# Queue choice for the stores of the final dense pairs, and where the first deferred steps are issued around the first branch-A attention pass

A Trainium2 kernel in Tile, reviewed for correctness before it was run.

## The reference

~~~python
import jax, jax.numpy as jnp
from jax import lax
import numpy as np
D_MODEL = 1024
BATCH = 1
SEQ = 1024
DEPTH = 1
HD = 64
QBLK = 128
A_GROUPS = 3
A_HEADS = 8
A_PATTERNS = ((128, 1), (512, 4), (2048, 16))
A_QKV_W = A_GROUPS * A_HEADS * HD
BRANCH_W = A_HEADS * HD
B_HEADS = 8
B_KV = 2
NSA_CMP_BLK = 32
NSA_CMP_STRIDE = 16
NSA_CMP_HIDDEN = 256
NSA_SEL_BLK = 64
NSA_N_SEL = 16
NSA_WINDOW = 512
C_HEADS = 8
C_KV = 2
C_WINDOW = 128
N_BRANCH = 3
DEEPNORM_ALPHA = (2 * DEPTH) ** 0.25
DEEPNORM_BETA = (8 * DEPTH) ** -0.25
LN_EPS = 1e-5
NEG = -1e30
FORCE_SCORE = 1e4
ATTN_SCALE = HD ** -0.5
IN_WIDTHS = (A_QKV_W, A_QKV_W, A_QKV_W, BRANCH_W,
             B_HEADS * HD, B_KV * HD, B_KV * HD, B_KV * HD, B_KV * HD, B_KV * HD, B_KV * HD,
             BRANCH_W, B_HEADS * 3,
             C_HEADS * HD, C_KV * HD, C_KV * HD, BRANCH_W,
             N_BRANCH * D_MODEL)
IN_COLS = sum(IN_WIDTHS)
kernel_name = "hybrid_dilated_nsa_swa_gated_deepnorm"
def alibi_slopes(n):
    return 2.0 ** (-8.0 * jnp.arange(1, n + 1, dtype=jnp.float32) / n)
def layer_norm(x, g, b):
    xf = x.astype(jnp.float32)
    mu = jnp.mean(xf, axis=-1, keepdims=True)
    var = jnp.mean(jnp.square(xf - mu), axis=-1, keepdims=True)
    return ((xf - mu) * lax.rsqrt(var + LN_EPS) * g.astype(jnp.float32) + b.astype(jnp.float32)).astype(x.dtype)
def banded_attention(q, k, v, slopes, window, dist_scale, sinks=None):
    B, L, H, Dh = q.shape
    Hkv = k.shape[2]
    G = H // Hkv
    nblk = -(-L // QBLK)
    Lp = nblk * QBLK
    nb = -(-window // QBLK)
    pad = Lp - L
    qp = jnp.pad(q, ((0, 0), (0, pad), (0, 0), (0, 0))).reshape(B, nblk, QBLK, Hkv, G, Dh)
    kp = jnp.pad(k, ((0, 0), (nb * QBLK, pad), (0, 0), (0, 0))).reshape(B, nblk + nb, QBLK, Hkv, Dh)
    vp = jnp.pad(v, ((0, 0), (nb * QBLK, pad), (0, 0), (0, 0))).reshape(B, nblk + nb, QBLK, Hkv, Dh)
    kc = jnp.concatenate([kp[:, i:i + nblk] for i in range(nb + 1)], axis=2)
    vc = jnp.concatenate([vp[:, i:i + nblk] for i in range(nb + 1)], axis=2)
    C = (nb + 1) * QBLK
    qi = jnp.arange(QBLK)[:, None]
    ci = jnp.arange(C)[None, :]
    dist = qi - ci + nb * QBLK
    kpos = jnp.arange(nblk)[:, None, None] * QBLK + ci[None] - nb * QBLK
    valid = (dist >= 0)[None] & (dist <= window)[None] & (kpos >= 0)
    s = jnp.einsum('bnikgd,bnckd->bnkgic', qp.astype(jnp.float32), kc.astype(jnp.float32)) * ATTN_SCALE
    s = s - (slopes.reshape(Hkv, G)[:, :, None, None] * dist_scale) * dist.astype(jnp.float32)
    s = jnp.where(valid[None, :, None, None], s, NEG)
    lse = jax.nn.logsumexp(s, axis=-1)
    if sinks is not None:
        lse = jnp.logaddexp(lse, sinks.astype(jnp.float32).reshape(Hkv, G)[:, :, None])
    p = jnp.exp(s - lse[..., None])
    o = jnp.einsum('bnkgic,bnckd->bnikgd', p, vc.astype(jnp.float32))
    o = o.reshape(B, Lp, H, Dh)[:, :L].astype(q.dtype)
    lse = lse.transpose(0, 1, 4, 2, 3).reshape(B, Lp, H)[:, :L]
    return o, lse
def dilated_attention(q, k, v, slopes, window, dilation):
    B, S, H, Dh = q.shape
    r = dilation
    def fold(t):
        return t.reshape(B, S // r, r, t.shape[2], Dh).transpose(0, 2, 1, 3, 4).reshape(B * r, S // r, t.shape[2], Dh)
    o, lse = banded_attention(fold(q), fold(k), fold(v), slopes, window // r, r)
    o = o.reshape(B, r, S // r, H, Dh).transpose(0, 2, 1, 3, 4).reshape(B, S, H, Dh)
    lse = lse.reshape(B, r, S // r, H).transpose(0, 2, 1, 3).reshape(B, S, H)
    return o, lse
def nsa_compress(x, w1, w2, pos):
    B, S, Hkv, Dh = x.shape
    ch = x.reshape(B, S // NSA_CMP_STRIDE, NSA_CMP_STRIDE, Hkv, Dh)
    blocks = jnp.concatenate([ch[:, :-1], ch[:, 1:]], axis=2)
    blocks = blocks + pos[None, None, :, None, :]
    ncmp = blocks.shape[1]
    flat = blocks.transpose(0, 1, 3, 2, 4).reshape(B, ncmp, Hkv, NSA_CMP_BLK * Dh)
    return jax.nn.gelu(flat @ w1) @ w2
def nsa_compressed_and_selected(q, kc, vc, ks, vs, slopes):
    B, S, H, Dh = q.shape
    Hkv = ks.shape[2]
    G = H // Hkv
    ncmp = kc.shape[1]
    nsel = S // NSA_SEL_BLK
    n_pick = min(NSA_N_SEL, nsel)
    nblk = S // QBLK
    cmp_start = jnp.arange(ncmp) * NSA_CMP_STRIDE
    cmp_end = cmp_start + NSA_CMP_BLK - 1
    sel_start = jnp.arange(nsel) * NSA_SEL_BLK
    overlap = ((cmp_start[:, None] < sel_start[None, :] + NSA_SEL_BLK)
               & (cmp_start[:, None] + NSA_CMP_BLK > sel_start[None, :])).astype(jnp.float32)
    slopes_kg = slopes.reshape(Hkv, G)
    kcf = kc.astype(jnp.float32)
    vcf = vc.astype(jnp.float32)
    kT = ks.transpose(0, 2, 1, 3)
    vT = vs.transpose(0, 2, 1, 3)
    bidx = jnp.arange(B)[:, None, None, None]
    hidx = jnp.arange(Hkv)[None, :, None, None]
    jsel = jnp.arange(nsel)[None, :]
    qb = q.reshape(B, nblk, QBLK, Hkv, G, Dh).transpose(1, 0, 2, 3, 4, 5)
    def block(args):
        n, qn = args
        t = n * QBLK + jnp.arange(QBLK)
        qf = qn.astype(jnp.float32)
        s = jnp.einsum('bikgd,bjkd->bkgij', qf, kcf) * ATTN_SCALE
        dist = (t[:, None] - cmp_end[None, :]).astype(jnp.float32)
        valid = dist >= 0
        s = jnp.where(valid, s - slopes_kg[:, :, None, None] * dist, NEG)
        m = jnp.max(s, axis=-1, keepdims=True)
        e = jnp.where(valid, jnp.exp(s - m), 0.0)
        den = jnp.sum(e, axis=-1, keepdims=True)
        p = e / jnp.where(den > 0, den, 1.0)
        o_cmp = jnp.einsum('bkgij,bjkd->bikgd', p, vcf)
        imp = jnp.einsum('bkgij,js->bkis', p, overlap)
        cur = (t // NSA_SEL_BLK)[:, None]
        forced = (jsel == 0) | (jsel == cur) | (jsel == cur - 1)
        allowed = jsel <= cur
        score = jnp.where(forced, FORCE_SCORE, jnp.where(allowed, imp, -1.0))
        _, idx = lax.top_k(score, n_pick)
        pos = (idx[..., None] * NSA_SEL_BLK + jnp.arange(NSA_SEL_BLK)).reshape(B, Hkv, QBLK, n_pick * NSA_SEL_BLK)
        ksel = kT[bidx, hidx, pos].astype(jnp.float32)
        vsel = vT[bidx, hidx, pos].astype(jnp.float32)
        s2 = jnp.einsum('bikgd,bkitd->bkgit', qf, ksel) * ATTN_SCALE
        d2 = (t[None, None, :, None] - pos)[:, :, None]
        s2 = s2 - slopes_kg[None, :, :, None, None] * d2.astype(jnp.float32)
        s2 = jnp.where(d2 >= 0, s2, NEG)
        p2 = jax.nn.softmax(s2, axis=-1)
        o_sel = jnp.einsum('bkgit,bkitd->bikgd', p2, vsel)
        return o_cmp, o_sel
    o_cmp, o_sel = lax.map(block, (jnp.arange(nblk), qb))
    o_cmp = o_cmp.transpose(1, 0, 2, 3, 4, 5).reshape(B, S, H, Dh).astype(q.dtype)
    o_sel = o_sel.transpose(1, 0, 2, 3, 4, 5).reshape(B, S, H, Dh).astype(q.dtype)
    return o_cmp, o_sel
def setup_inputs(seed: int = 0) -> dict:
    key = jax.random.key(seed)
    ks = jax.random.split(key, 11)
    x = jax.random.normal(ks[0], (BATCH, SEQ, D_MODEL), jnp.float32)
    w_in = jax.random.normal(ks[1], (DEPTH, D_MODEL, IN_COLS), jnp.float32) * D_MODEL ** -0.5
    b_in = 0.02 * jax.random.normal(ks[2], (DEPTH, IN_COLS), jnp.float32)
    w_cmp1 = jax.random.normal(ks[3], (DEPTH, 2, NSA_CMP_BLK * HD, NSA_CMP_HIDDEN), jnp.float32) * (NSA_CMP_BLK * HD) ** -0.5
    w_cmp2 = jax.random.normal(ks[4], (DEPTH, 2, NSA_CMP_HIDDEN, HD), jnp.float32) * NSA_CMP_HIDDEN ** -0.5
    cmp_pos = 0.02 * jax.random.normal(ks[5], (DEPTH, 2, NSA_CMP_BLK, HD), jnp.float32)
    sinks = 0.5 * jax.random.normal(ks[6], (DEPTH, C_HEADS), jnp.float32)
    w_branch = jax.random.normal(ks[7], (DEPTH, N_BRANCH, BRANCH_W, D_MODEL), jnp.float32) * (BRANCH_W ** -0.5 * DEEPNORM_BETA)
    w_out = jax.random.normal(ks[8], (DEPTH, D_MODEL, D_MODEL), jnp.float32) * (D_MODEL ** -0.5 * DEEPNORM_BETA)
    ln_g = 1.0 + 0.02 * jax.random.normal(ks[9], (DEPTH, D_MODEL), jnp.float32)
    ln_b = 0.02 * jax.random.normal(ks[10], (DEPTH, D_MODEL), jnp.float32)
    return {"x": x, "w_in": w_in, "b_in": b_in, "w_cmp1": w_cmp1, "w_cmp2": w_cmp2,
            "cmp_pos": cmp_pos, "sinks": sinks, "w_branch": w_branch, "w_out": w_out,
            "ln_g": ln_g, "ln_b": ln_b}
def reference(x, w_in, b_in, w_cmp1, w_cmp2, cmp_pos, sinks, w_branch, w_out, ln_g, ln_b):
    B, S, _ = x.shape
    split_at = np.cumsum(IN_WIDTHS)[:-1].tolist()
    a_slopes = alibi_slopes(A_GROUPS * A_HEADS).reshape(A_GROUPS, A_HEADS)
    b_slopes = alibi_slopes(B_HEADS)
    c_slopes = alibi_slopes(C_HEADS)
    for l in range(DEPTH):
        h = x @ w_in[l] + b_in[l]
        (aq, ak, av, ag, bq, bck, bcv, bsk, bsv, bwk, bwv, bg, bgate,
         cq, ck, cv, cg, mg) = jnp.split(h, split_at, axis=-1)
        aq = aq.reshape(B, S, A_GROUPS, A_HEADS, HD)
        ak = ak.reshape(B, S, A_GROUPS, A_HEADS, HD)
        av = av.reshape(B, S, A_GROUPS, A_HEADS, HD)
        outs, lses = [], []
        for gi, (win, dil) in enumerate(A_PATTERNS):
            o, lse = dilated_attention(aq[:, :, gi], ak[:, :, gi], av[:, :, gi], a_slopes[gi], win, dil)
            outs.append(o)
            lses.append(lse)
        wts = jax.nn.softmax(jnp.stack(lses), axis=0)
        ya = jnp.sum(wts[..., None] * jnp.stack(outs).astype(jnp.float32), axis=0)
        ya = ya.reshape(B, S, BRANCH_W).astype(x.dtype) * jax.nn.silu(ag)
        bq4 = bq.reshape(B, S, B_HEADS, HD)
        kcmp = nsa_compress(bck.reshape(B, S, B_KV, HD), w_cmp1[l, 0], w_cmp2[l, 0], cmp_pos[l, 0])
        vcmp = nsa_compress(bcv.reshape(B, S, B_KV, HD), w_cmp1[l, 1], w_cmp2[l, 1], cmp_pos[l, 1])
        o_cmp, o_sel = nsa_compressed_and_selected(bq4, kcmp, vcmp, bsk.reshape(B, S, B_KV, HD),
                                                   bsv.reshape(B, S, B_KV, HD), b_slopes)
        o_win, _ = banded_attention(bq4, bwk.reshape(B, S, B_KV, HD), bwv.reshape(B, S, B_KV, HD),
                                    b_slopes, NSA_WINDOW - 1, 1)
        gts = jax.nn.sigmoid(bgate.reshape(B, S, B_HEADS, 3))
        yb = gts[..., 0:1] * o_cmp + gts[..., 1:2] * o_sel + gts[..., 2:3] * o_win
        yb = yb.reshape(B, S, BRANCH_W).astype(x.dtype) * jax.nn.silu(bg)
        o_c, _ = banded_attention(cq.reshape(B, S, C_HEADS, HD), ck.reshape(B, S, C_KV, HD),
                                  cv.reshape(B, S, C_KV, HD), c_slopes, C_WINDOW - 1, 1, sinks=sinks[l])
        yc = o_c.reshape(B, S, BRANCH_W).astype(x.dtype) * jax.nn.silu(cg)
        mg = jax.nn.sigmoid(mg.reshape(B, S, N_BRANCH, D_MODEL))
        merged = (mg[:, :, 0] * (ya @ w_branch[l, 0])
                  + mg[:, :, 1] * (yb @ w_branch[l, 1])
                  + mg[:, :, 2] * (yc @ w_branch[l, 2]))
        y = (merged @ w_out[l]).astype(x.dtype)
        x = layer_norm(DEEPNORM_ALPHA * x + y, ln_g[l], ln_b[l])
    return x
_drawn_inputs = setup_inputs
def setup_inputs(seed=0):
    import zlib
    import numpy as np
    out = dict(_drawn_inputs(seed))
    spreads = {}
    factors = {'b_in': 8.0, 'cmp_pos': 64.0, 'sinks': 23.617, 'ln_g': 8.107, 'ln_b': 8.315}
    for name, (base, spread) in spreads.items():
        noise = np.random.default_rng([zlib.crc32(name.encode()), seed]).standard_normal(out[name].shape)
        drawn = base * np.exp(spread * noise) if base else spread * noise
        out[name] = __import__('jax').numpy.asarray(drawn.astype(out[name].dtype))
    for name, factor in factors.items():
        out[name] = (out[name] * factor).astype(out[name].dtype)
    return out
~~~

## The kernel before

This version passed the check below.

Parts that the change does not touch are left out, as marked.

~~~python
from contextlib import ExitStack
import numpy as np
import concourse.bass as bass
import concourse.tile as tile
from concourse import mybir
from concourse._compat import with_exitstack
F32 = mybir.dt.float32
F32R = mybir.dt.float32r
AF = mybir.ActivationFunctionType
OP = mybir.AluOpType
PSUM = bass.MemoryType.PSUM
P = 128
S = 1024
D = 1024
KT = 8
NB = 8
BIG = 1.0e30
INIT = 3.0e38
ALPHA = 2.0 ** 0.25
EPS = 1e-5
SEL_W, CMP_W = 1024, 120
TILES = {}
# ... lines 23 to 41 left out
NT = _n
# ... lines 43 to 47 left out
    cols = np.zeros((NT, P), np.int64)
    i = np.arange(P)
    for key, n in TILES.items():
        if isinstance(key, str):
            cols[n] = at[key] + i
        elif key[0] in ("aq", "ak", "av"):
            cols[n] = at[key[0]] + 512 * key[2] + 128 * key[1] + i
        elif key[0] == "ag":
            cols[n] = at["ag"] + 128 * key[1] + i
        elif key[0] == "mg":
            cols[n] = at["mg"] + 1024 * key[1] + 128 * key[2] + i
        else:
            cols[n] = at[key[0]] + np.where(i < 64, 64 * key[1] + i, 64 * (key[1] + 4) + i - 64)
    return cols, at["bgate"] + np.arange(24)
def _constants():
    f = np.float32
    p = np.arange(P)[:, None]
    u = np.arange(SEL_W)[None, :]
    d = p + 896 - u
    sel = np.where(d >= 0, d, BIG).astype(f)
    v = np.arange(P)[None, :]
    far = np.where(v > p, p + 512 - v, BIG).astype(f)
    u = np.arange(CMP_W)[None, :]
    d = p - 16 * (u - 56) - 31
    cmp_ = np.where(d >= 0, d, BIG).astype(f)
    i, r = p % 32, p // 32
    v = np.arange(256)[None, :]
    d = i + 224 - v
    g1 = np.where((d >= 0) & (d <= 128), 4 * d, BIG).astype(f)
    g2 = np.where((d >= 0) & (d <= 512) & (d % 4 == 0), 4 * d, BIG).astype(f)
    d = 4 * i + r + 128 - v
    g0 = np.where((d >= 0) & (d <= 128), d, BIG).astype(f)
    d = p + 128 - v
    c = np.where((d >= 0) & (d <= 127), d, BIG).astype(f)
    ident = np.eye(P, dtype=f)
    rows = (p >= 31).astype(f)
    return np.concatenate([ident, rows, sel, far, cmp_, g1, g2, g0, c], axis=1)
C_ID, C_ROW, C_SEL = 0, 128, 129
C_A = C_SEL + SEL_W + P + CMP_W
C_C = C_A + 768
B_STRIP = SEL_W + P + CMP_W
NG, NH, NE, NPS = 22, 33, 4, 4
LAG_MID, LAG_BACK = 3.5, 2.0
NWOP = 9
C1, C2 = 2, 4
AHEAD, AHEAD_LAST, Y_FIRST = 2, 2, "b"
A_BR = dict(by_tile=1, wide=True)
C_BR = dict(by_tile=1)
NPR = 3
C_FIRST, B_FIRST = (2, 0), (5, 3)
A_FILL = {(0, 0): 3, (0, 1): 1, (0, 2): 2, (0, 3): 3, (0, 4): 3, (0, 5): 1, (0, 6): 1, (0, 7): 2, (3, 5): 1, (3, 7): 1}
A_FILL.update({(1 + i // 8, i % 8): 1 for i in range(14)})
NFIRST = 3
T_FILL = ((0, 1), (1, 1), (1, 1), (1, 2))
ORDER = {"c": ((0, 1, 2, 3), (4, 5, 6, 7)), "b": ((0, 1, 2, 3), (6, 7, 4, 5))}
@with_exitstack
def trunk(ctx: ExitStack, tc: tile.TileContext, xt, x, w, wg, bt, bv, bg, w1, w2, pos, sinks, wbr, wout,
          lng, lnb, const, out):
    nc = tc.nc
    a_slope = [float(2.0 ** (-8.0 * (i + 1) / 24)) for i in range(24)]
    b_slope = [float(2.0 ** -(i + 1)) for i in range(8)]
    cpool = ctx.enter_context(tc.tile_pool(name="cpool", bufs=1))
    dpsum = tc.tile_pool(name="psum", bufs=8, space=PSUM)
    psum = dpsum.__enter__()
    dram = ctx.enter_context(tc.tile_pool(name="dram", bufs=1, space=bass.MemoryType.DRAM))
    ident = cpool.tile([P, P], F32, name="ident")
    btile = cpool.tile([P, NT], F32, name="btile")
    sink = cpool.tile([P, 8], F32, name="sink")
    nsink = cpool.tile([P, 8], F32, name="nsink")
    gts = cpool.tile([P, 8, 24], F32, name="gts")
    rowm = cpool.tile([P, 1], F32, name="rowm")
    ydram, ystored = {}, {}
    hdram = {}
    def load(dst, src):
        nc.sync.dma_start(out=dst, in_=src)
    def store(dst, src):
        nc.sync.dma_start(out=dst, in_=src)
    free = {"act": 0.0, "dve": 0.0, "pool": 0.0, "now": 0.0}
    def busy(e, us):
        free[e] = max(free[e], free["now"]) + us
    def pick(**us):
        e = min(us, key=lambda k: max(free[k], free["now"]) + us[k])
        busy(e, us[e])
        return e
    def width(ap):
        return int(np.prod(ap.shape[1:])) / 1000.0
    def evac_copy(o, i):
        n = width(i)
        if pick(act=0.05 + 0.84 * n, dve=0.07 + 1.04 * n) == "act":
            nc.scalar.copy(o, i)
        else:
            nc.vector.tensor_copy(o, i)
    def high(o, i):
        n = width(i)
        if pick(act=0.1 + 0.84 * n, dve=0.07 + 0.53 * n) == "act":
            nc.scalar.copy(o, i)
        else:
            nc.vector.tensor_copy(o, i)
    def combine(op, o, a, b):
        n = width(a)
        e = nc.gpsimd if pick(dve=0.07 + 1.04 * n, pool=0.1 + 2.2 * n) == "pool" else nc.vector
        e.tensor_tensor(o, a, b, op=op)
    def split(o_hi, o_lo, i):
        high(o_hi, i)
        combine(OP.subtract, o_lo, i, o_hi.bitcast(F32))
    def mm3(ps, hi, lo, mh, ml, first, last):
        n = len(mh)
        for k in range(n):
            h, l = hi[:, k * P:(k + 1) * P], lo[:, k * P:(k + 1) * P]
# ... lines 157 to 159 left out
    XOPS = ("b11", "b22", "t3", "b21", "t2", "t1")
    kept = tc.tile_pool(name="kept", bufs=1, side="right")
    kpool = kept.__enter__()
    dpool = tc.tile_pool(name="dpool", bufs=2)
    dp = dpool.__enter__()
    xh, xl = {}, {}
    xh["t4"] = [kpool.tile([P, 512], F32R, name=f"xh_t4{j}", bufs=1) for j in range(4)]
    xl["t4"] = [kpool.tile([P, 512], F32R, name=f"xl_t4{j}", bufs=1) for j in range(4)]
    for o in XOPS:
        xh[o] = [dp.tile([P, 512], F32R, name=f"xh_{o}{j}", bufs=1) for j in range(4)]
        xl[o] = [dp.tile([P, 512], F32R, name=f"xl_{o}{j}", bufs=1) for j in range(4)]
    pairs = [(("mg", 0, 0), ("mg", 0, 1)), (("mg", 0, 2), ("mg", 0, 3)), (("cq", 0), ("cq", 1)), (("cq", 2), ("cq", 3)), ("ck", "cv")]
    for p in (0, 2):
        for g in range(3):
            pairs += [((t, p, g), (t, p + 1, g)) for t in ("aq", "ak")]
    pairs += [("values", g) for g in range(3)]
    pairs += [("bck", "bcv"), ("bsk", "bwk"), ("bsv", "bwv"), (("bq", 0), ("bq", 1)), (("bq", 2), ("bq", 3))]
    for br in "abc":
        pairs += [((br + "g", p), (br + "g", p + 1)) for p in (0, 2)]
    for b in range(3):
        pairs += [(("mg", b, d), ("mg", b, d + 1)) for d in range(0, 8, 2) if b or d > 2]
    order = pairs[::-1]
    def weights(n1, n2):
        return dp.tile([P, 2, 1024], F32, tag="raw", name=f"w{n1}", bufs=2), n1, n2
    def wsplit(v, o, n, hi, lo, e):
        both = dp.tile([P, 2, 512], F32R, tag="wop", name=f"{o}_{n}", bufs=NWOP)
# ... lines 186 to 197 left out
    def two(tag, name, bufs):
        t_ = dp.tile([P, 2, 512], F32, tag=tag, name=name, bufs=bufs)
        return t_[:, 0], t_[:, 1]
    wgt = dp.tile([P, 4 * KT, 32], F32, tag="tm", name="wgt", bufs=3)[:, :KT]
    load(wgt, wg)
    gp = psum.tile([P, NB, 24], F32, tag="ps", name="gp")
    early = []
    def start_pair(k1, k2):
        raw, n1, n2 = weights(TILES[k1], TILES[k2])
        load(raw[:, 0], w[n1])
        u = {"raw": raw, "hi": {}, "lo": {}, "done": 0}
        u["ps"] = [psum.tile([P, 512], F32, tag="ps", name=f"de{n1}_{i}") for i in range(2)]
        for i, o in enumerate(("a11", "a12")):
            wsplit(raw[:, 0, i * 512:(i + 1) * 512], o, n1, u["hi"], u["lo"], nc.vector)
        early.append(u)
    ts = []
    def tsplits():
# ... lines 215 to 217 left out
    for j in range(4):
        r = []
        for i in range(2):
            if 2 * j + i < 5:
                t_ = dp.tile([P, S], F32, tag="out", name=f"xr{i}{j}", bufs=5)
                load(t_, xt[j + 4 * i])
                r.append((t_[:, :512], t_[:, 512:]))
            else:
                t_ = dp.tile([P, 2, 512], F32, tag="wop", name=f"xr{i}{j}", bufs=NWOP)
# ... lines 227 to 243 left out
        nc.vector.tensor_sub(v["t4"], v["b21"], v["t2"])
        for u in early:
            for jj in range(u["done"], j + 1):
                for i, (a, b) in enumerate((("a11", "b11"), ("a12", "b21"))):
# ... lines 248 to 252 left out
        if j == 2:
            for u, (k1, k2) in zip(early, order):
                load(u["raw"][:, 1], w[TILES[k2]])
        if j == 3:
            load(btile, bt)
            for i, (u, (k1, k2)) in enumerate(zip(early, order)):
                t_ = two("out" if i else "tm", f"s12{TILES[k1]}", 5 if i else 3) + two("out", f"s43{TILES[k1]}", 5)
                u["v"] = dict(zip(("s1", "s2", "s4", "s3"), t_))
                w_sums(u["v"], u["raw"], nc.vector)
                wsplit(u["v"]["s4"], "s4", TILES[k1], u["hi"], u["lo"], nc.vector)
                u["ps"].append(psum.tile([P, 512], F32, tag="ps", name=f"de{TILES[k1]}_2"))
                mm3(u["ps"][2], u["hi"]["s4"], u["lo"]["s4"], xh["b22"], xl["b22"], True, True)
        if j:
            tsplits()
    def small_setup():
        load(ident, const[:, C_ID:C_ID + P])
        load(rowm, const[:, C_ROW:C_ROW + 1])
        load(sink, sinks.to_broadcast([P, 8]))
        nc.vector.tensor_scalar(nsink, sink, -1.0, None, op0=OP.mult)
    def gates_b():
        bgb = dp.tile([P, 24], F32, tag="sel2", name="bgb", bufs=1)
        load(bgb, bg.to_broadcast([P, 24]))
        nc.vector.tensor_tensor(gts, gp, bgb[:, None, :].to_broadcast([P, 8, 24]), op=OP.add)
        nc.scalar.activation(gts, gts, AF.Tanh, scale=0.5)
        nc.vector.tensor_scalar(gts, gts, 0.5, 0.5, op0=OP.mult, op1=OP.add)
        nc.vector.tensor_scalar(gts[:, 0, 0:24:3], gts[:, 0, 0:24:3], rowm, None, op0=OP.mult)
    def stack(key, o):
        hi = [dp.tile([P, S], F32R, tag="out", name="hi", bufs=5) for s in range(2)]
# ... lines 281 to 295 left out
        lo = [o.bitcast(F32R), dp.tile([P, S], F32R, tag="out", name="lo", bufs=5)]
# ... lines 297 to 304 left out
    def early_sums(u, k1, c1):
        n1 = TILES[k1]
        u["c1"] = c1
        nc.scalar.copy(u["c1"], u["ps"][0])
        u["o1"] = dp.tile([P, S], F32, tag="out", name=f"o{n1}", bufs=5)
        nc.vector.scalar_tensor_tensor(u["o1"][:, :512], u["ps"][1], btile[:, n1:n1 + 1], u["c1"],
                                       op0=OP.add, op1=OP.add)
    def dense_pair(k1, k2, queue, u):
        n1, n2 = TILES[k1], TILES[k2]
        if u:
            raw, hi, lo = u["raw"], u["hi"], u["lo"]
        else:
            raw, hi, lo = weights(n1, n2)[0], {}, {}
            load(raw[:, 0], w[n1])
            load(raw[:, 1], w[n2])
        if k1[0] == "aq":
            nc.vector.tensor_scalar(raw, raw, -0.125, None, op0=OP.mult)
            b1, b2 = btq[:, n1:n1 + 1], btq[:, n2:n2 + 1]
        else:
            b1, b2 = btile[:, n1:n1 + 1], btile[:, n2:n2 + 1]
        v = u["v"] if u else dict(zip(("s1", "s2", "s3", "s4"), two("st", f"s12_{n1}", 2) + two("st", f"s34_{n1}", 2)))
        def split(o):
            wsplit(v[o], o, n1, hi, lo, nc.vector if u is early[0] else nc.gpsimd)
        if not u:
            v["a11"] = raw[:, 0, :512]
            split("a11")
            w_sums(v, raw, nc.vector)
        put_off = not u and (k1[0] == "mg" or k1[0] in ("bg", "cg"))
        for o in ("s2", "s1", "s3", "a22") if u else ("s2", "s1", "a12", "s3", "s4", "a22"):
            if o != "a22" or not put_off:
                split(o)
            elif (k1, k2) in order[-2:]:
                ready[k2] = [kstrip(f"l{x}{n2}", 512, F32R) for x in "hl"]
                nc.scalar.copy(ready[k2][0], v["a22"])
                nc.gpsimd.tensor_sub(ready[k2][1], v["a22"], ready[k2][0].bitcast(F32))
        ps = [u and i == 0 or psum.tile([P, 512], F32, tag="ps", name=f"dn{n1}_{i}") for i in range(5)]
        tm = dict(zip(("c1", "c5", "c2", "c3"), two("tm", f"c15{n1}", 3) + two("tm", f"c23{n1}", 3)))
        def prod(i, a, b, first, last):
            mm3(ps[i], hi[a], lo[a], xh[b], xl[b], first, last)
        o1 = u["o1"] if u else dp.tile([P, S], F32, tag="out", name=f"o{n1}", bufs=5)
        o2 = dp.tile([P, S], F32, tag="out", name=f"o{n2}", bufs=5)
# ... lines 346 to 362 left out
        if u:
            d, e = half(o1, 1, k1, ps[0])
            nc.vector.scalar_tensor_tensor(d, e, b1, half(o1, 1, k1, tm["c2"])[1], op0=OP.add, op1=OP.add)
        prod(2, "s1", "t1", True, True)
        nc.scalar.activation(tm["c5"], ps[2], AF.Identity, bias=b2, scale=1.0)
        if u:
            d = half(o1, 1, k1, ps[2])[0]
            nc.vector.tensor_add(d, d, half(o1, 1, k1, ps[2])[1])
        else:
            prod(0, "a12", "b21", False, True)
            d, e = half(o1, 0, k1, ps[0])
            nc.scalar.activation(d, e, AF.Identity, bias=b1, scale=1.0)
        prod(3, "s3", "t3", True, True)
        nc.vector.tensor_add(tm["c3"], ps[3], tm["c2"])
        d, e = half(o2, 1, k2, tm["c3"])
        nc.gpsimd.tensor_add(d, e, half(o2, 1, k2, tm["c5"])[1])
        if not u:
            prod(2, "s4", "b22", False, True)
            d, e = half(o1, 1, k1, ps[2])
            nc.vector.scalar_tensor_tensor(d, e, b1, half(o1, 1, k1, tm["c2"])[1], op0=OP.add, op1=OP.add)
        if put_off:
            later[k2] = dram.tile([P, 512], F32, name=f"l{n2}")
            queue.dma_start(out=later[k2], in_=tm["c3"])
        else:
            prod(4, "a22", "t4", True, True)
            d, e = half(o2, 0, k2, ps[4])
            nc.vector.scalar_tensor_tensor(d, e, b2, half(o2, 0, k2, tm["c3"])[1], op0=OP.add, op1=OP.add)
        for k, o in ((k1, o1), (k2, o2)):
            if k[0] in ("bq", "cq") or k in ("bsk", "bwk", "ck") or k[0] in ("aq", "ak") and k[2] == 0:
                parts = stack(k, o)
                hdram[k] = [dram.tile([P, S], F32, name=f"h{TILES[k]}_{i}") for i in range(len(parts))]
# ... lines 394 to 403 left out
            elif k[0] in ("ag", "bg", "cg"):
                t_ = dp.tile([P, S], F32, tag="out", name="gt", bufs=5)[:, at]
# ... lines 406 to 408 left out
            hdram[k] = dram.tile([P, S], F32, name=f"h{TILES[k]}")
            queue.dma_start(out=hdram[k][:, at], in_=o)
    def dense_values(g):
# ... lines 412 to 415 left out
        bias = dp.tile([P, 2, 512], F32, tag="out", name=f"vb{g}", bufs=5)
        load(bias[:, 0], bv[g:g + 1].to_broadcast([P, 512]))
        nc.gpsimd.tensor_sub(bias[:, 1, :256], bias[:, 0, :256], bias[:, 0, 256:])
        b1, b2, b12 = [t_[:, None, :].to_broadcast([P, 2, 256]) for t_ in (
            bias[:, 0, :256], bias[:, 0, 256:], bias[:, 1, :256])]
        def big(tag, o, bufs, dt=F32):
            return dp.tile([P, 2, 512], dt, tag=tag, name=f"v{o}{g}", bufs=bufs)
# ... lines 423 to 425 left out
        def split(o):
            hi[o], lo[o] = big("wop", f"h{o}", NWOP, F32R), big("wop", f"l{o}", NWOP, F32R)
            nc.scalar.copy(hi[o], v[o])
            nc.gpsimd.tensor_sub(lo[o], v[o], hi[o].bitcast(F32))
        def prod(ps, a, b, first, last):
            for t_ in range(4):
# ... lines 432 to 439 left out
        def banks(i):
            return [psum.tile([P, 512], F32, tag="ps", name=f"vn{g}_{i}{j}") for j in range(2)]
# ... lines 442 to 450 left out
        def leave(m, c, t_):
            for q in range(2):
                k = "av", 2 * m + q, g
                if k not in hdram:
                    hdram[k] = dram.tile([S, P], F32, name=f"h{TILES[k]}")
# ... lines 456 to 481 left out
        for o, i in zip(block(o11), flat(c12)):
            nc.gpsimd.tensor_add(o, i.rearrange("p t (q d) -> p t q d", q=2),
                                 b12.rearrange("p t (q d) -> p t q d", q=2))
        p2 = banks(2)
# ... lines 486 to 494 left out
        p3 = banks(3)
        prod(p3, "s3", "t3", True, True)
        for o, i, c in zip(flat(c3), bank(p3), flat(c12)):
            nc.vector.tensor_add(o, i, c)
        for o, i in zip(block(o21), four(flat(c3))):
            nc.gpsimd.tensor_add(o, o, i)
        leave(1, 1, o21)
        prod(p2, "s4", "b22", False, True)
        for o, i in zip(block(o11), four(bank(p2))):
            nc.vector.tensor_add(o, i, o)
        leave(0, 1, o11)
        p4 = banks(4)
        prod(p4, "a22", "t4", True, True)
        o20 = big("out", "o20", 5)
        for o, i, c in zip(block(o20), four(bank(p4)), four(flat(c3))):
            nc.vector.tensor_add(o, i, c)
        leave(1, 0, o20)
    def fold(key):
        if key in ("bck", "bcv"):
            return 2
        return 4 if key[0] in ("aq", "ak") and key[2] > 0 else 1
    turning = []
    later, ready = {}, {}
    def kstrip(name, n, dt=F32):
        return kpool.tile([P, n], dt, tag="ks", name=name, bufs=4)
    def to_tokens(k, vt):
        v = dp.tile([P, 8, P], F32, tag="out", name="vt", bufs=5)
        for h in range(2):
            tp = psum.tile([P, 4, P], F32, tag="ps", name="tv")
            for j in range(4):
                nc.tensor.transpose(tp[:, j], vt[:, (4 * h + j) * P:(4 * h + j + 1) * P], ident)
            evac_copy(v[:, 4 * h:4 * h + 4], tp)
        hdram[k] = dram.tile([P, S], F32, name=f"h{TILES[k]}")
        store(hdram[k], v.rearrange("p a b -> p (a b)"))
    small_setup()
    gates_b()
    kc = [cpool.tile([P, 64], F32R, name=f"kc{i}") for i in range(4)]
    vc = cpool.tile([P, 2, 64], F32, name="vc")
    nc.gpsimd.memset(vc, 0.0)
    btq = cpool.tile([P, NT], F32, name="btq")
    nc.vector.tensor_scalar(btq, btile, -0.125, None, op0=OP.mult)
    tsplits()
    c1 = two("tm", "c1", 3)
    for u, (k1, k2) in zip(early, order):
        early_sums(u, k1, c1[0])
        c1 = c1[1:]
    for i, (k1, k2) in enumerate(order):
        if k1 == "values":
            dense_values(k2)
            continue
        dense_pair(k1, k2, nc.gpsimd if i == len(pairs) - 1 else nc.sync, early[i] if i < len(early) else None)
    dpsum.__exit__(None, None, None)
    dpool.__exit__(None, None, None)
    pools = {}
    def pool(name, **kw):
        pools[name] = tc.tile_pool(name=name, reuse_waits="tile", **kw)
        return pools[name].__enter__()
    def close(name):
        pools.pop(name).__exit__(None, None, None)
    psum = pool("apsum", bufs=2, space=PSUM)
    ap = pool("ab", bufs=2)
    def slot(name, dt=F32, shape=(P, 1024)):
        return ap.tile(list(shape), dt, tag="g", name=name, bufs=NG)
    def hslot(name, dt=F32, shape=(P, 512)):
        return ap.tile(list(shape), dt, tag="h", name=name, bufs=NH)
    def etile(n, name, i):
        return ap.tile([P, n], F32, tag=f"e{i}", name=name, bufs=NE)
    def small(n, tag):
        return ap.tile([P, n], F32, tag=tag, name=tag, bufs=8)
    def ps_s(shape, name):
        return psum.tile(shape, F32, tag="s", name=name, bufs=NPS)
    def ps_t(shape, name):
        return psum.tile(shape, F32, tag="tr", name=name, bufs=NPR)
    def ps_v(name):
        return psum.tile([P, 4, P], F32, tag="pv", name=name, bufs=8 - NPS - NPR)
    waiting = {"mid": [], "back": []}
    def drain(stage, left):
        q = waiting[stage]
        while q and sum(u[0] for u in q[1:]) >= left:
            u = q.pop(0)
            u[1 if stage == "mid" else 2]()
            if stage == "mid":
                waiting["back"].append(u)
                drain("back", LAG_BACK)
    def unit(us, front, mid, back):
        free["now"] += us
        front()
        waiting["mid"].append([us, mid, back])
        drain("mid", LAG_MID)
    def flush(n=0):
        while waiting["mid"] or waiting["back"]:
            q = waiting["mid" if waiting["mid"] else "back"]
            u = q.pop(0)
            if q is waiting["mid"]:
                u[1]()
                waiting["back"].append(u)
            else:
                u[2]()
            filled(n)
    def softmin(e, ps, strip, init, m, scale=1.0):
        busy("dve", 0.08 + 1.04 * width(e))
# ... lines 596 to 599 left out
    def scale_by(e, c):
        n = width(e)
        if pick(dve=0.13 + 0.53 * n, act=0.19 + 0.84 * n) == "dve":
            nc.vector.tensor_scalar(e, e, c, None, op0=OP.mult)
        else:
            nc.scalar.activation(e, e, AF.Copy, scale=c)
    def gated(key, pv, gate, cols, view=lambda t: t):
# ... lines 607 to 611 left out
        if (key, h) not in ydram:
            ydram[key, h] = dram.tile([P, 512], F32, name="y_%s%d_%d" % (*key, h))
        nc.gpsimd.dma_start(out=ydram[key, h][:, c:c + n], in_=y)
        ystored[key, h] = ystored.get((key, h), 0) + n
    def fetch_values(p, g):
# ... lines 617 to 622 left out
    def fetch(key, t):
        load(t if len(t.shape) == 2 else t.rearrange("p a b -> p (a b)"), hdram[key])
        return t
    def branch_steps(br, out_tile, halves=(0, 1), ahead=AHEAD, wide=False, by_tile=0):
# ... lines 627 to 643 left out
        def prepare_w(h, d):
# ... lines 645 to 651 left out
            load(th, hdram["mg", bi, d][:, h * 512:(h + 1) * 512])
            before = None
            if br != "a":
                before = hslot(f"ma{br}{d}")
                load(before, mdram[h, d])
            wt[h, d] = hi, lo, th, before
        def step(h, d):
            hi, lo, th, before = wt.pop((h, d))
            ps = psum.tile([P, 512], F32, tag="s", name="dbr", bufs=NPS)
# ... lines 661 to 663 left out
            nc.vector.scalar_tensor_tensor(m, th, 1.0, ps, op0=OP.add, op1=OP.mult)
            if before is not None:
                combine(OP.add, m, m, before)
            out_tile(h, d, m)
# ... lines 668 to 673 left out
    def spill(h, d, m):
        mdram[h, d] = dram.tile([P, 512], F32, name=f"m_{h}{d}")
        store(mdram[h, d], m)
    fill = []
    def filled(n=1):
        for _ in range(n):
            if fill:
# ... lines 681 to 686 left out
    def late_steps():
        keys_ = sorted(later, key=lambda k: (k not in ready, k[0] != "mg" or k[1] > 0, k[0] == "mg", k[1:]))
        parts = {}
        def prepare(k):
# ... lines 691 to 699 left out
            busy("act", 0.6)
            nc.gpsimd.tensor_sub(lo, raw, hi.bitcast(F32))
            parts[k] = hi, lo, c
        def step(k):
# ... lines 704 to 719 left out
        def both(i):
            if i + 1 < len(keys_) and i + 1 > len(ready):
                prepare(keys_[i + 1])
            step(keys_[i])
        def begin():
            for k in keys_[:len(ready)]:
                prepare(k)
        steps = [(2.7, lambda i=i: both(i)) for i in range(len(keys_))]
        n = len(ready)
        return [(0, begin)] + steps[:n] + [(0, lambda: prepare(keys_[n]))] + steps[n:]
    def compress_steps(which):
# ... lines 731 to 733 left out
        def loads():
            h = hdram["bck" if which == 0 else "bcv"]
            d["k2"] = slot(f"k2{which}", shape=(P, 2, 512))
            for o in range(2):
                load(d["k2"][64 * o:64 * o + 64], h[:, 512 * o:512 * o + 512].rearrange("(s p) c -> p s c", s=2))
            d["pt"] = ap.tile([P, 16], F32, tag="pos", name=f"pos{which}", bufs=2)
            load(d["pt"], pos[which])
# ... lines 741 to 745 left out
        def first(c):
# ... lines 747 to 751 left out
            for j in range(2):
                o = 2 * c + j
                i, to = d["k2"][:, :, o:o + 8 * 62 + 1:8], st[:, j].rearrange("p (s n) -> p s n", s=2)
                if pick(act=0.35, dve=0.25) == "act":
                    nc.scalar.activation(to, i, AF.Identity, bias=d["pt"][:, o:o + 1], scale=1.0)
                else:
                    nc.vector.tensor_scalar(to, i, d["pt"][:, o:o + 1], None, op0=OP.add)
            for j in range(2):
                nc.tensor.matmul(d["ph"][:126], st[:, j, :126], w1s[c][:, j], start=(c == 0 and j == 0),
# ... lines 761 to 778 left out
        def second_k():
# ... lines 780 to 786 left out
            nc.vector.memset(t, 0.0)
            nc.vector.tensor_scalar(t[:, :63], po[:, :63], 0.5, None, op0=OP.mult)
            for s in range(2):
                a, b = slice(64 * s, 64 * s + 64), slice(64 - 64 * s, 128 - 64 * s)
# ... lines 791 to 793 left out
        def second_v():
            hT, wt = d["hT"], d["wt"]
            po = ps_t([P, 2, 64], "pvc")
            for s in range(2):
                for c in range(2):
                    nc.tensor.matmul(po[64:127, s], hT[:, c, 63 * s:63 * s + 63], wt[:, c],
                                     start=(c == 0 and s == 0), stop=(c == 1), skip_group_check=True)
            nc.vector.tensor_scalar(vc[64:127], po[64:127], 0.5, None, op0=OP.mult)
        return [(0, loads)] + [(1.0, lambda c=c: first(c)) for c in range(8)] + [
            (0, gelu), (0.3, turn), (0.3, second_v if which else second_k)]
    def a_load(p, also=lambda: None):
        t = {g: [fetch((x, p, g), slot(f"{x}{p}{g}")) for x in ("aq", "ak")] for g in (1, 2)}
        t[0] = [a_near(p, 0)]
# ... lines 807 to 815 left out
    def a_attention(p, t):
        strips = []
        for s in range(2):
            st = kstrip(f"ast{p}{s}", 768) if p else slot(f"ast{p}{s}", shape=(P, 768))
            h = 2 * p + s
            for i, g in enumerate((1, 2, 0)):
                nc.vector.tensor_scalar(st[:, 256 * i:256 * i + 256],
                                        con_a[:, 256 * i:256 * i + 256],
                                        a_slope[8 * g + h], None, op0=OP.mult)
            strips.append(st)
        u_, st = fetch(("ag", p), slot(f"ag{p}")), {}
        for b in range(NB):
            if b == 2:
                t[0].insert(1, a_near(p, 1))
            unit(1.6 + 0.1 * b, *a_unit(p, b, t, strips, u_, st))
            filled(A_FILL.get((p, b), 0))
    def a_unit(p, b, t, strips, gate, st):
        v0, (q1, k1, v1), (q2, k2, v2) = t[0][-1], t[1], t[2]
        v1, v2 = [v.rearrange("p (c r) d -> p r c d", r=4) for v in (v1, v2)]
        gb, bl = divmod(b, 4)
# ... lines 836 to 842 left out
        def front():
            mn, den, rc = small(2, "mn"), small(2, "den"), small(2, "rc")
            u["e"], ps = [etile(tot, "ae", s) for s in range(2)], [ps_s([P, 2, 256], "as1") for s in range(2)]
            for s in range(2):
                hs = slice(64 * s, 64 * s + 64)
                if wid < npad:
                    nc.gpsimd.memset(u["e"][s][:, :2 * npad].rearrange("p (g c) -> p g c", g=2)[:, :, wid:], BIG)
                for i, (q, k) in enumerate(((q1, k1), (q2, k2))):
                    for r in range(4):
                        nc.tensor.matmul(ps[s][32 * r:32 * r + 32, i, :wid],
# ... lines 853 to 924 left out
    def keys(key, first=None):
        n = 64 if first else 0
        ts = [xp.tile([P, 1024 + n], F32, name=f"{key}{i}", bufs=1) if first else slot(f"{key}{i}") for i in range(4)]
# ... lines 928 to 932 left out
    def values(key):
        return fetch(key, slot(key, shape=(P, 8, P)) if key == "cv" else xp.tile([P, 8, P], F32, name=key, bufs=1))
# ... lines 935 to 939 left out
    def halves(br, us, unit_of, first):
        for h in range(2):
            if (br, h) == ("b", 1):
                fill.extend(first_b)
            for pp in range(2):
# ... lines 945 to 953 left out
                for j, b in enumerate(ORDER[br][h]):
                    for p in ps:
# ... lines 956 to 958 left out
                        if i >= first[h]:
                            filled(-(-len(fill) // (n - i)))
                        unit(us(b), *unit_of(p, b, qs[p], gates, state))
    def turned(state, b, s, c, w):
# ... lines 963 to 966 left out
    def products(state, b, p, vs, w, br, gates):
# ... lines 968 to 972 left out
        for j, v in enumerate(vs):
            for s in range(2):
                nc.tensor.matmul(pv[64 * s:64 * s + 64, :, b % 2], v[s], state[b, s, j // w][:, j % w],
                                 start=(j == 0), stop=(j == len(vs) - 1), skip_group_check=True)
        if b % 2 == 1:
            c = b % 4 // 2 * 256
# ... lines 979 to 982 left out
    def b_unit(p, b, qs, gates, state):
# ... lines 984 to 1029 left out
        def mid():
            nfar = (near + far) // P
            for s in range(2):
                e1, e2 = u["e1"][s], u["e2"][s]
                units = [(e1, j * P) for j in range(b + 1)] + [(e2, j * P) for j in range(nfar)] + [(e2, tot - P)]
                for u0 in range(0, len(units), 4):
                    us = units[u0:u0 + 4]
                    tp = ps_t([P, 4, P], "btp")
                    for j, (e, k) in enumerate(us):
                        nc.tensor.transpose(tp[:, j], e[:, k:k + P], ident)
                    evac_copy(turned(state, b, s, u0, 4)[:, :len(us), p % 2], tp[:, :len(us)])
        def back():
            vs = [vse[:, j] for j in range(b + 1)]
# ... lines 1043 to 1047 left out
    def c_unit(p, b, qs, gates, state):
# ... lines 1049 to 1051 left out
        def front():
# ... lines 1053 to 1056 left out
            for s in range(2):
                h = p + 4 * s
                nc.gpsimd.tensor_copy(u["e"][s][:, n:n + 1], nsink[:, h:h + 1])
                softmin(u["e"][s][:, :n], ps[s][:, :n], con_c[:, 256 - n:256], nsink[:, h:h + 1], mn[:, s:s + 1],
                        b_slope[h])
# ... lines 1062 to 1092 left out
        ms[h, d] = hslot(f"mh{h}{d}", F32R), hslot(f"ml{h}{d}", F32R)
        split(*ms[h, d], m)
    late = []
    def block_out(b, n=(0, 0)):
        h, cm = b // 4, slice(b % 4 * P, b % 4 * P + P)
        c = slice(b * P, (b + 1) * P)
        cols = [slice(i * 512, (i + 1) * 512) for i in range(2)]
        xr, sq = etile(1024, f"xres{b}", 0), etile(1024, f"sq{b}", 0)
        load(xr, x[c, :])
        nc.scalar.mul(xr, xr, ALPHA)
        sm = small(12, "ln")
        sum0, sum1, shift, half_, q0, q1, mean, d, e, v, r, f = [sm[:, i:i + 1] for i in range(12)]
        for i, ch in enumerate(cols):
            ps = ps_s([P, 512], "do")
            for k in range(KT):
                (mh, ml), (hi, lo) = ms[h, k], wo[k, i]
                nc.tensor.matmul(ps, mh[:, cm], hi, start=(k == 0), stop=False)
                nc.tensor.matmul(ps, mh[:, cm], lo, start=False, stop=False)
                nc.tensor.matmul(ps, ml[:, cm], hi, start=False, stop=(k == KT - 1))
            nc.vector.scalar_tensor_tensor(xr[:, ch], ps, 0.25, xr[:, ch], op0=OP.mult, op1=OP.add,
                                           accum_out=(sum0, sum1)[i])
            if i == 0:
                nc.vector.tensor_scalar(shift, sum0, -2.0 / D, None, op0=OP.mult)
                nc.vector.tensor_scalar(half_, sum0, -1.0 / D, None, op0=OP.mult)
            nc.scalar.activation(sq[:, ch], xr[:, ch], AF.Square, bias=shift, scale=1.0, accum_out=(q0, q1)[i])
            if i == 0:
                nc.vector.tensor_scalar(e, q0, 0.25 / D, 0.25 * EPS, op0=OP.mult, op1=OP.add)
            filled(n[i])
        nc.vector.scalar_tensor_tensor(mean, sum1, -1.0 / D, half_, op0=OP.mult, op1=OP.add)
        nc.vector.tensor_sub(d, mean, shift)
        nc.vector.scalar_tensor_tensor(d, d, -0.25, d, op0=OP.mult, op1=OP.mult)
        nc.vector.tensor_add(e, e, d)
        nc.vector.scalar_tensor_tensor(v, q1, 0.25 / D, e, op0=OP.mult, op1=OP.add)
        nc.scalar.activation(r, v, AF.Sqrt)
        for ch in cols:
            nc.vector.scalar_tensor_tensor(sq[:, ch], xr[:, ch], mean, gb[:, ch], op0=OP.add, op1=OP.mult)
        nc.vector.reciprocal(f, r)
        nc.vector.scalar_tensor_tensor(f, v, f, r, op0=OP.mult, op1=OP.add)
        nc.vector.reciprocal(f, f)
        for ch in cols if b == NB - 1 else [slice(0, D)]:
            nc.vector.scalar_tensor_tensor(sq[:, ch], sq[:, ch], f, bb[:, ch], op0=OP.mult, op1=OP.add)
            late.append((out[c, ch], sq[:, ch]))
    def leave(n=0):
        while len(late) > n:
            store(*late.pop(0))
    con_a = slot("con_a", shape=(P, 768))
    load(con_a, const[:, C_A:C_A + 768])
    t = a_load(0)
    late_ = late_steps()
    fill += late_[:NFIRST] + compress_steps(0) + late_[NFIRST:] + compress_steps(1)
    a_attention(0, t)
    con_c = ap.tile([P, 256], F32, name="con_c", bufs=1)
    load(con_c, const[:, C_C:C_C + 256])
    con_f = ap.tile([P, P + CMP_W], F32, name="con_f", bufs=1)
    load(con_f, const[:, C_SEL + SEL_W:C_SEL + B_STRIP])
    for p in range(1, 4):
        if p == 3:
            *fill[:], turn, second = fill
            first_a = branch_steps("a", spill, **A_BR)
            fill += first_a[:C1] + [turn] + first_a[C1:C2] + [second] + first_a[C2:]
        a_attention(p, a_load(p))
    kept.__exit__(None, None, None)
    xp = pool("extra", bufs=1, side="right")
    kc_, vcc = keys("ck"), values("cv")
    halves("c", lambda b: 0.9, c_unit, C_FIRST)
    con_b = slot("con_b")
    load(con_b, const[:, C_SEL:C_SEL + SEL_W])
    kse, kwi = keys("bsk", kc), keys("bwk")
    vse, vwi = values("bsv"), values("bwv")
    fill += branch_steps("c", spill, **C_BR)
    first_b, last_b = branch_steps("b", spill, (0,)), branch_steps("b", merged, (1,), AHEAD_LAST, True)
    halves("b", lambda b: 0.7 + 0.35 * 2 * (min(b + 1, 5) + b + 1), b_unit, B_FIRST)
    filled(99)
    out_weights(0)
    flush()
    out_weights(1)
    gb, bb = slot("lng"), slot("lnb")
    load(gb, lng.to_broadcast([P, D]))
    load(bb, lnb.to_broadcast([P, D]))
    fill += last_b
    for b in range(4):
        block_out(b, T_FILL[b])
    filled(99)
    leave(1)
    for b in range(4, 8):
        block_out(b)
        leave(0 if b == 7 else 1)
    close("extra")
    close("ab")
    close("apsum")
def build(arrays):
    import concourse.bacc as bacc
    nc = bacc.Bacc("TRN2", target_bir_lowering=False, num_devices=1, dynamic_dma_scratch_size=4096)
    args = [nc.dram_tensor(f"in_{n}", a.shape, mybir.dt.from_np(a.dtype), kind="ExternalInput").ap()
            for n, a in arrays.items()]
    out = nc.dram_tensor("out_0", (S, D), F32, kind="ExternalOutput").ap()
    with tile.TileContext(nc, schedule_with_timeline_sim=True) as tc:
        trunk(tc, *args, out)
    return nc
def layout(inputs):
    g = {k: np.asarray(v) for k, v in inputs.items()}
# ... lines 1194 to 1225 left out
~~~

## The change

The change smooths the hand-over from the dense projections to branch-A attention. The result stores of the last two dense pairs, instead of only the last, go out on the GpSimd DMA queue, so the sync queue is free to issue the attention loads. The first two deferred steps, which load stored partial sums and finish one product whose split weights are already in SBUF, are issued before the first attention unit to give TensorE work while the Q/K/V loads arrive. The fill count after that unit drops from 3 to 1, so the total amount of fill work is unchanged.

~~~diff
--- before.py
+++ after.py
@@ -94,9 +94,9 @@
 A_BR = dict(by_tile=1, wide=True)
 C_BR = dict(by_tile=1)
 NPR = 3
 C_FIRST, B_FIRST = (2, 0), (5, 3)
-A_FILL = {(0, 0): 3, (0, 1): 1, (0, 2): 2, (0, 3): 3, (0, 4): 3, (0, 5): 1, (0, 6): 1, (0, 7): 2, (3, 5): 1, (3, 7): 1}
+A_FILL = {(0, 0): 1, (0, 1): 1, (0, 2): 2, (0, 3): 3, (0, 4): 3, (0, 5): 1, (0, 6): 1, (0, 7): 2, (3, 5): 1, (3, 7): 1}
 A_FILL.update({(1 + i // 8, i % 8): 1 for i in range(14)})
 NFIRST = 3
 T_FILL = ((0, 1), (1, 1), (1, 1), (1, 2))
 ORDER = {"c": ((0, 1, 2, 3), (4, 5, 6, 7)), "b": ((0, 1, 2, 3), (6, 7, 4, 5))}
@@ -541,9 +541,9 @@
     for i, (k1, k2) in enumerate(order):
         if k1 == "values":
             dense_values(k2)
             continue
-        dense_pair(k1, k2, nc.gpsimd if i == len(pairs) - 1 else nc.sync, early[i] if i < len(early) else None)
+        dense_pair(k1, k2, nc.gpsimd if i >= len(pairs) - 2 else nc.sync, early[i] if i < len(early) else None)
     dpsum.__exit__(None, None, None)
     dpool.__exit__(None, None, None)
     pools = {}
     def pool(name, **kw):
@@ -1139,8 +1139,9 @@
     load(con_a, const[:, C_A:C_A + 768])
     t = a_load(0)
     late_ = late_steps()
     fill += late_[:NFIRST] + compress_steps(0) + late_[NFIRST:] + compress_steps(1)
+    filled(2)
     a_attention(0, t)
     con_c = ap.tile([P, 256], F32, name="con_c", bufs=1)
     load(con_c, const[:, C_C:C_C + 256])
     con_f = ap.tile([P, P + CMP_W], F32, name="con_f", bufs=1)
~~~

## The check

The check is the build for the chip, then a run in the instruction-level simulator with its race detector on. The run must end, and the outputs must be finite and agree with the reference within bounds. The ways it can end:

A. it passes
B. a data race: two accesses to the same memory (SBUF, PSUM or DRAM) that nothing orders, a PSUM bank conflict among them
C. a semaphore race: a wait that different increments can meet, or an increment or clear that is not ordered with a wait and can change what the wait sees
D. deadlock or hang: instructions wait on each other for ever, whether the build finds the cycle, the simulator stops, or the run times out
E. NaN or inf turns up in an output or on the way
F. wrong values: finite, but they differ from the reference by more than the check allows
G. a read of memory that was never written or still holds another tile's data, or an access out of bounds
H. the build refuses the kernel: no space, an operand or instruction that the hardware rules do not allow, or a check of the builder such as low-precision accumulation
I. the chip stops the program with an error

## The review, before the run

**Which pairs change queue.** `order = pairs[::-1]`, so `i >= len(pairs) - 2` selects `pairs[1]` = mg(0,2)/mg(0,3) and `pairs[0]` = mg(0,0)/mg(0,1). Both take the `put_off` path and both lie in `order[-2:]`, so `ready` is filled for both. The newly moved pair is the same kind as the pair that already used GpSimd. Its transfers are `later[k2]` and the `hdram[k][:, at]` stores, F32 to F32 from SBUF to DRAM. They use no transpose or PSUM operand, so the software queue may carry them.

**Ordering of those stores.** The writer is now a GpSimd DMA. The readers are sync loads in `prepare` and in branch "a" (`load(th, hdram["mg", bi, d]...)`). Both sides are accesses to tiles of the `dram` pool, so Tile places the semaphore wait. The last pair already used this cross-queue pattern and passed. The sources, such as `tm["c3"]`, live in `dpool`, whose space later pools reuse. Their release must wait for the DMA, and the old last pair made the same demand.

**GpSimd queue load.** About three more transfers of 128 rows, 2 to 4 KiB per row, join the queue. Attention already sends every `ydram` piece through it. A DMA held for DVE can delay the next pair's GpSimd splits, but those splits do not feed the held DMA. This costs time and makes no cycle.

**Fill arithmetic.** `ready` holds two keys, so `late_` begins `begin, both(0), both(1), prepare(keys_[2])`. With `NFIRST = 3`, the first three are at the head of `fill`.
- Before: unit (0,0), then three steps.
- After: `filled(2)`, unit (0,0), then one step.
- `for _ in range(n)` makes calls additive, and 2+1 = 3.

Pass p=0 consumes 16 either way (3+1+2+3+3+1+1+2 against 2+1+1+2+3+3+1+1+2). Passes p=1 and p=2 add 14, giving 30. Assuming two early pairs, there are 14 deferred keys, so `late_` has 16 entries and the two compress lists have 12 each, 40 in all. Ten remain at p=3, and `*fill[:], turn, second = fill` still unpacks the intended last two.

**Do the early steps have their inputs?** `begin` and `both(0)` follow the close of `dpool`, the opening of `apsum` and `ab`, and `late_steps()` itself. The `t4` operands and the `ready` strips are in `kept`, closed only after pass 3. `both(0)` prepares nothing further, because `i + 1 > len(ready)` is 1 > 2.

**Slots.** The one new overlap is what `begin` prepares for the second key, now held across the strips, the gate fetch and the front of unit 0. Formerly `begin` ran with all of those already allocated, plus both prepared keys. The new live set at unit 0 is no larger than that old peak, so tags "g" (22) and "h" (33) see no new maximum. Tag "ks" has 4 buffers: four `ready` tiles, with the next users being the strips of p=1, long after both steps.

**PSUM.** Step 0 may take a bank before the first scores do. It has its own tile and its evacuation does not depend on unit 0, so the bank returns. The old code also handed banks between late steps and scores.

**Engine picks.** Moving 2.7 of `free["now"]` can flip `pick`. Every alternative is legal: `evac_copy` and `high` choose ACT or DVE, and the visible `combine` calls have SBUF operands, so GpSimd never meets PSUM there. Arithmetic stays fp32 with the same expressions.

**Numerics and uninitialised reads.** No shape, index, memset or start flag changes. The pad memset to `BIG` in the unit front is untouched.

**Least trust.** The pool hand-over deserves it: GpSimd stores from `dpool` can still be in flight when `ab`, opened with `reuse_waits="tile"`, comes to use the same addresses, so each write there must wait for the stores from its own bytes. More stores now rely on it, and the bodies of `prepare` and `step` are not shown. The previous last pair already exercised the same mechanism.

Chances: A 0.88, B 0.03, C 0.01, D 0.03, E 0.005, F 0.015, G 0.01, H 0.015, I 0.005.

Forecast: A

## The result

The version passed the check. It also gave the right result on a Trainium2 chip.

## An earlier try

An earlier version of this change deadlocked:

~~~text
DeadlockException: Deadlock detected!
Tile yb2_15277 (needed by I-15278, InstTensorCopy from kernel.py::145) is waiting for a slot of tag 'g' of pool 'ab' (bufs=20); all of that tag's slots are held by lnb_15200, lng_15199, wos00_15006, wos01_15160, wos10_15017, wos11_15165, wos20_15028, wos21_15170, wos30_15039, wos31_15175, wos40_15050, wos41_15180, wos50_15061, wos51_15185, wos60_15072, wos61_15190, wos70_15083, wos71_15195, yb0_15267, yb1_15272.
If the tiles on a line above must be live at the same time, raise bufs= for their tag or give some of them another tag.
  line 1222, in kernel: nc = build(arrays)
  line 1189, in build: with tile.TileContext(nc, schedule_with_timeline_sim=True) as tc:
~~~

From that version to this one:

~~~diff
--- before.py
+++ after.py
@@ -80,28 +80,28 @@
     d = p + 128 - v
     c = np.where((d >= 0) & (d <= 127), d, BIG).astype(f)
     ident = np.eye(P, dtype=f)
     rows = (p >= 31).astype(f)
     return np.concatenate([ident, rows, sel, far, cmp_, g1, g2, g0, c], axis=1)
 C_ID, C_ROW, C_SEL = 0, 128, 129
 C_A = C_SEL + SEL_W + P + CMP_W
 C_C = C_A + 768
 B_STRIP = SEL_W + P + CMP_W
-NG, NH, NE, NPS = 20, 35, 4, 4
+NG, NH, NE, NPS = 22, 33, 4, 4
 LAG_MID, LAG_BACK = 3.5, 2.0
 NWOP = 9
 C1, C2 = 2, 4
 AHEAD, AHEAD_LAST, Y_FIRST = 2, 2, "b"
 A_BR = dict(by_tile=1, wide=True)
 C_BR = dict(by_tile=1)
 NPR = 3
 C_FIRST, B_FIRST = (2, 0), (5, 3)
-A_FILL = {(0, 0): 3, (0, 1): 1, (0, 2): 2, (0, 3): 3, (0, 4): 3, (0, 5): 1, (0, 6): 1, (0, 7): 2, (3, 5): 1, (3, 7): 1}
+A_FILL = {(0, 0): 1, (0, 1): 1, (0, 2): 2, (0, 3): 3, (0, 4): 3, (0, 5): 1, (0, 6): 1, (0, 7): 2, (3, 5): 1, (3, 7): 1}
 A_FILL.update({(1 + i // 8, i % 8): 1 for i in range(14)})
 NFIRST = 3
 T_FILL = ((0, 1), (1, 1), (1, 1), (1, 2))
 ORDER = {"c": ((0, 1, 2, 3), (4, 5, 6, 7)), "b": ((0, 1, 2, 3), (6, 7, 4, 5))}
 @with_exitstack
 def trunk(ctx: ExitStack, tc: tile.TileContext, xt, x, w, wg, bt, bv, bg, w1, w2, pos, sinks, wbr, wout,
           lng, lnb, const, out):
     nc = tc.nc
     a_slope = [float(2.0 ** (-8.0 * (i + 1) / 24)) for i in range(24)]
@@ -536,19 +536,19 @@
     tsplits()
     c1 = two("tm", "c1", 3)
     for u, (k1, k2) in zip(early, order):
         early_sums(u, k1, c1[0])
         c1 = c1[1:]
     for i, (k1, k2) in enumerate(order):
         if k1 == "values":
             dense_values(k2)
             continue
-        dense_pair(k1, k2, nc.gpsimd if i == len(pairs) - 1 else nc.sync, early[i] if i < len(early) else None)
+        dense_pair(k1, k2, nc.gpsimd if i >= len(pairs) - 2 else nc.sync, early[i] if i < len(early) else None)
     dpsum.__exit__(None, None, None)
     dpool.__exit__(None, None, None)
     pools = {}
     def pool(name, **kw):
         pools[name] = tc.tile_pool(name=name, reuse_waits="tile", **kw)
         return pools[name].__enter__()
     def close(name):
         pools.pop(name).__exit__(None, None, None)
     psum = pool("apsum", bufs=2, space=PSUM)
@@ -1134,18 +1134,19 @@
             late.append((out[c, ch], sq[:, ch]))
     def leave(n=0):
         while len(late) > n:
             store(*late.pop(0))
     con_a = slot("con_a", shape=(P, 768))
     load(con_a, const[:, C_A:C_A + 768])
     t = a_load(0)
     late_ = late_steps()
     fill += late_[:NFIRST] + compress_steps(0) + late_[NFIRST:] + compress_steps(1)
+    filled(2)
     a_attention(0, t)
     con_c = ap.tile([P, 256], F32, name="con_c", bufs=1)
     load(con_c, const[:, C_C:C_C + 256])
     con_f = ap.tile([P, P + CMP_W], F32, name="con_f", bufs=1)
     load(con_f, const[:, C_SEL + SEL_W:C_SEL + B_STRIP])
     for p in range(1, 4):
         if p == 3:
             *fill[:], turn, second = fill
             first_a = branch_steps("a", spill, **A_BR)
~~~

## Which parts matter

Each of these was run through the same check:

- the change without its part at lines 98 to 98 (from `A_FILL = {(0, 0): 3, (0, 1): 1, (0, 2): 2, (0, 3): 3, (0, 4): 3, (0, 5`) of the kernel before: passed the check
- the change without its part at lines 545 to 545 (from `dense_pair(k1, k2, nc.gpsimd if i == len(pairs) - 1 else nc.sync, earl`) of the kernel before: passed the check
- the change without its part at lines 1143 to 1143 (from `a_attention(0, t)`) of the kernel before: passed the check

## Why

**The tight place is slot count, and it lies far from the edit.** The earlier try, set against the kernel before, differs only in `NG, NH, NE, NPS = 20, 35, 4, 4`. The kernel before, with 22 and 33, passed. So that line alone decides between deadlock and pass, and since the message names tag 'g' while 'h' was the larger in the try, `NG` is the number that counts.

The message lists 20 holders: 16 `wos` tiles, `lng`, `lnb`, `yb0` and `yb1`. In code order the `wos` tiles, `lng` and `lnb` come first, through `out_weights(0)`, `out_weights(1)` and `gb, bb = slot("lng"), slot("lnb")`. `yb0`, `yb1` and the waiter, `yb2`, come after `fill += last_b`.

`block_out(7)` still uses the `wo` operands, `gb` and `bb`. For h = 1 it reads `ms[h, k]`, which the last branch steps write through `merged`. The waiter therefore needs a slot whose holders end only after work that needs the waiter. The branch width of 512 makes four `yb` tiles of 128 rows, so 16 + 2 + 4 = 22, which equals `NG`. That four are live together is inferred.

The change leaves this tail alone. It moves two steps at the head of branch A, long before `out_weights(0)`. One more long-lived 'g' tile in the tail would probably have brought the deadlock back (not run).

**Fill order.** `filled(2)` takes steps from the head of the same list that the units use, so their relative order stays. Two steps before the unit plus one after equal the former three. With two early pairs, as the two halves of `c1 = two("tm", "c1", 3)` suggest, the list has 16 + 12 + 12 = 40 entries. Passes 0 to 2 use 30 if `filled`, whose body is partly left out, takes one entry per count. At p = 3, `*fill[:], turn, second = fill` then still finds the intended last two.

Two of the runs with a part left out shift this count, and both passed. With the table at 3 and `filled(2)` kept, 32 are used. With the table at 1 and no `filled(2)`, 28 are used. The remaining deferred dense entries are 15 to 27, counted from 0, between the two compress lists, so even 28 is enough for them to precede `kept.__exit__`. The balance of 1 + 2 keeps the schedule but is not what correctness hangs on.

**Inputs of the early steps.** The first three entries are `begin`, `both(0)` and `both(1)`. The `t4` operands and the `ready` strips come from `kpool`, whose pool `kept` is closed after pass 3. In `both(0)` the test `i + 1 > len(ready)` is 1 > 2, so nothing further is prepared. Had `ready` been filled in `dp`, these steps would have outlived their pool (not run).

**The moved stores.** `i >= len(pairs) - 2` adds the pair mg(0,2)/mg(0,3). Its stores go to tiles of the `dram` pool, and later loads on the sync queue read those tiles. Tile tracks both accesses and places the wait. The store sources also hold `dpool` space until the stores end. The last pair already stored this way in the version that passed, and the run with the old queue test passed too. A buffer that Tile does not track would need a hand-written wait; the Trainium skill, "DMA: Bandwidth & Descriptors", says that only the full completion count orders one DMA after another.

**Not settled.** No run shows whether the change is faster. No run removes exactly two parts, and none tries `NG` at 21. The hand-over from `dpool` to the pools opened with `reuse_waits="tile"` is supported by clean runs, not by a failing neighbour.

## On a chip

The chip run gave the right values for this version, but the simulator pass leaves the benefit of the queue move open: the Trainium skill, "SBUF — State Buffer", says that DMAs issued from GpSimd can wait for descriptors while VectorE holds the shared port pair. This rests on that skill page; no timing is shown.

## The review in hindsight

The forecast was right. The steps that carried it were the fill count ("Passes p=1 and p=2 add 14, giving 30"), the finding that `both(0)` prepares nothing further, and the finding that the moved pair repeats what the last pair already did. The runs with a part left out passed at counts of 28 and 32, so the exact 30 was not needed; the other two findings are consistent with the passing runs but were not tested apart.

The slot check was right, but it leaves a premise unsaid. It reads "so tags "g" (22) and "h" (33) see no new maximum", but it counts only around unit 0. The earlier try shows that 'g' binds in the tail: 16 `wos` tiles, `lng`, `lnb` and the `yb` tiles. Listing the slots alive through `block_out`, which needs the bodies left out of the print, would have shown the near-full place and stated the premise, namely that the change does not reach it.

The trust was placed least in the pool hand-over; the one neighbouring failure that is known was about slots.

## What to carry to other kernels

When steps of a deferred list are issued earlier, check three things: that the list keeps its order, that the operands' pool is open at the new place, and that enough steps are done before a pool closes, without using up those that a later unpacking of the list takes. Count each tag's live slots where long-lived tiles pile up, which may be at the far end of the kernel. Here 20 slots deadlocked and 22 passed. For a store moved to another DMA queue, check that its source and target are tiles that Tile tracks, so that the waits are placed, and that the new queue can carry the transfer; an existing store of the same kind on that queue is good evidence, not proof.
